# A change to a kernel

A Trainium2 kernel in raw Bass. Each change is traced through the code before it is run; then its result is given, and at the end why.

## The inputs

From the reference program:

~~~python
D_MODEL = 1024
BATCH = 1
SEQ = 512
DEPTH = 2
D_MIX = D_MODEL
RET_HEADS = 8
RET_DK = 64
RET_DV = 64
RET_CHUNK = 128
ROPE_BASE = 10000.0
NSA_HEADS = 8
NSA_KV_HEADS = 2
NSA_GROUP = NSA_HEADS // NSA_KV_HEADS
NSA_DH = 64
CMP_BLOCK = 32
CMP_STRIDE = 16
CMP_HIDDEN = 4 * NSA_DH
SLC_BLOCK = 64
SLC_TOPN = 16
WINDOW = 512
Q_BLOCK = 128
D_FF = 2816
CONV_WIDTH = 3
RMS_EPS = 1e-6
SEL_FORCE = 1e3
NEG_INF = -1e30
IN_SPLITS = (RET_HEADS * RET_DK, RET_HEADS * RET_DK, RET_HEADS * RET_DV, RET_HEADS * RET_DV, NSA_HEADS * NSA_DH, 6 * NSA_KV_HEADS * NSA_DH, 3 * NSA_HEADS)
IN_COLS = 2 * RET_HEADS * RET_DK + 2 * RET_HEADS * RET_DV + NSA_HEADS * NSA_DH + 6 * NSA_KV_HEADS * NSA_DH + 3 * NSA_HEADS
kernel_name = 'hybrid_retnet_nsa_convffn_sandwich'
_drawn_inputs = setup_inputs
def setup_inputs(seed: int = 0) -> dict:
    key = jax.random.key(seed)
    ks = jax.random.split(key, 24)
    nrm = lambda k, shape, s: jax.random.normal(k, shape, jnp.float32) * s
    gain = lambda k: 1.0 + 0.05 * jax.random.normal(k, (DEPTH, D_MODEL), jnp.float32)
    L = CMP_BLOCK * NSA_DH
    return {
        'x': nrm(ks[0], (BATCH, SEQ, D_MODEL), 1.0),
        'ln_mix_pre': gain(ks[1]),
        'ln_mix_post': gain(ks[2]),
        'ln_ffn_pre': gain(ks[3]),
        'ln_ffn_post': gain(ks[4]),
        'w_in': nrm(ks[5], (DEPTH, D_MODEL, IN_COLS), D_MODEL ** -0.5),
        'w_out': nrm(ks[6], (DEPTH, D_MIX, D_MODEL), D_MIX ** -0.5),
        'cmp_k_pos': nrm(ks[7], (DEPTH, CMP_BLOCK, NSA_DH), 0.1),
        'cmp_k_w1': nrm(ks[8], (DEPTH, L, CMP_HIDDEN), L ** -0.5),
        'cmp_k_b1': nrm(ks[9], (DEPTH, CMP_HIDDEN), 0.01),
        'cmp_k_w2': nrm(ks[10], (DEPTH, CMP_HIDDEN, NSA_DH), CMP_HIDDEN ** -0.5),
        'cmp_k_b2': nrm(ks[11], (DEPTH, NSA_DH), 0.01),
        'cmp_v_pos': nrm(ks[12], (DEPTH, CMP_BLOCK, NSA_DH), 0.1),
        'cmp_v_w1': nrm(ks[13], (DEPTH, L, CMP_HIDDEN), L ** -0.5),
        'cmp_v_b1': nrm(ks[14], (DEPTH, CMP_HIDDEN), 0.01),
        'cmp_v_w2': nrm(ks[15], (DEPTH, CMP_HIDDEN, NSA_DH), CMP_HIDDEN ** -0.5),
        'cmp_v_b2': nrm(ks[16], (DEPTH, NSA_DH), 0.01),
        'ffn_w_up': nrm(ks[17], (DEPTH, D_MODEL, 2 * D_FF), D_MODEL ** -0.5),
        'ffn_conv_w': nrm(ks[18], (DEPTH, CONV_WIDTH, 2 * D_FF), CONV_WIDTH ** -0.5),
        'ffn_conv_b': nrm(ks[19], (DEPTH, 2 * D_FF), 0.01),
        'ffn_w_down': nrm(ks[20], (DEPTH, D_FF, D_MODEL), D_FF ** -0.5),
    }
def setup_inputs(seed=0):
    import zlib
    import numpy as np
    out = dict(_drawn_inputs(seed))
    spreads = {}
    factors = {'cmp_k_pos': 6.716,
     'cmp_k_b1': 64.0,
     'cmp_k_b2': 64.0,
     'cmp_v_b1': 8.0,
     'cmp_v_b2': 4.471,
     'ffn_conv_b': 4.197}
    for name, (base, spread) in spreads.items():
        noise = np.random.default_rng([zlib.crc32(name.encode()), seed]).standard_normal(out[name].shape)
        drawn = base * np.exp(spread * noise) if base else spread * noise
        out[name] = jnp.asarray(drawn.astype(out[name].dtype))
    for name, factor in factors.items():
        out[name] = (out[name] * factor).astype(out[name].dtype)
    return out
~~~

## The kernel

This version passes the check below. Parts that the changes do not touch are left out, as marked.

~~~python
from contextlib import ExitStack
import numpy as np
import concourse.bass as bass
from concourse import mybir
F32 = mybir.dt.float32
F32R = mybir.dt.float32r
BF16 = mybir.dt.bfloat16
ACT = mybir.ActivationFunctionType
ALU = mybir.AluOpType
AXX = mybir.AxisListType.X
P = 128
DEPTH, SEQ, D = 2, 512, 1024
T = SEQ // P
KD = D // P
RH, DK = 8, 64
NH, NKV, DH = 8, 2, 64
G = NH // NKV
CB, CS = 32, 16
NC = (SEQ - CB) // CS + 1
NCP = 32
HID = 4 * DH
FF = 2816
KF = FF // P
# ... lines 24 to 29 left out
CW = 1024
RING = 4
# ... lines 32 to 40 left out
C_UP = C_WO + 8
C_DN = C_UP + 2 * KF
NCH = C_DN + KF
# ... lines 44 to 48 left out
O_DE = O_BD + P
O_ID = O_DE + 4
O_CA = O_ID + P
O_CM = O_CA + P
O_II = O_CM + T * NCP
NCONST = O_II + P // 2
# ... lines 55 to 59 left out
NPAR = Q_CV + 2 * KF * 4
# ... lines 61 to 66 left out
def build(nc, x_in, wstream, gains, pars, b2v_in, consts, x_out):
    ctx = ExitStack()
    with ctx:
        def sb(name, shape, dt=F32, stack=ctx):
            return stack.enter_context(nc.sbuf_tensor(name, shape, dt))
        sems = {}
        def sem(name, per_layer, start=0):
            s = ctx.enter_context(nc.semaphore(name))
            sems[name] = (s, per_layer, start)
            return s
        def upto(s, layer, count):
            per, start = next((n, f) for q, n, f in sems.values() if q is s)
            assert count + start > 0, s
            return layer * per + (count + start)
        const = sb("const", [P, NCONST])
# ... lines 82 to 85 left out
        act_hi = sb("act_hi", [P, KD, SEQ], F32R)
        act_lo = sb("act_lo", [P, KD, SEQ], F32R)
        raw = sb("raw", [P, RING, CW])
        w_hi = sb("w_hi", [P, RING, CW], F32R)
        w_lo = sb("w_lo", [P, RING, CW], F32R)
# ... lines 91 to 112 left out
        VS = sb("VS", [P, T, 2 * NKV, 2 * DH], F32R)
# ... lines 114 to 138 left out
            zs = sb("zs", [P, 16, 2, NKV * NCP], F32R, ret)
            hraw = sb("hraw", [P, HID], F32, ret)
            hid = sb("hid", [P, 2, 2, NKV * NCP], F32, ret)
        with ExitStack() as att:
            pt_h = sb("pt_h", [P, 2, G * P], F32R, att)
            pt_l = sb("pt_l", [P, 2, G * P], F32R, att)
            E = sb("E", [P, EB, G, SEQ], F32, att)
            QS = sb("QS", [P, NH, SEQ], F32R, att)
            KH = sb("KH", [P, 2 * NKV, SEQ], F32R, att)
            KL = sb("KL", [P, 2 * NKV, SEQ], F32R, att)
            o_a = sb("o_a", [DH, G * P], F32, att)
            o_f = sb("o_f", [P, 2, P], F32, att)
            cE = sb("cE", [P, T * NKV * G, NCP], F32, att)
# ... lines 152 to 157 stand in the diff
        nsin = const[:, O_NSIN:O_DM].rearrange("p (t f) -> p t f", t=T)
        dmask = const[:, O_DM:O_XI].rearrange("p (h c) -> p h c", h=RH)
        xi = const[:, O_XI:O_ZE].rearrange("p (a c) -> p a c", a=4)
        zeta = const[:, O_ZE:O_BD]
        bdiag = const[:, O_BD:O_DE]
        decay = const[:, O_DE:O_ID]
        ident = const[:, O_ID:O_CA]
        fold = const[:, O_II:NCONST]
        r32 = lambda ap: ap.bitcast(F32)
        AHEAD = 8
        raw_loaded = [sem(f"raw_loaded{s}", 16 * len(range(s, NCH, RING))) for s in range(RING)]
# ... lines 169 to 175 stand in the diff
        par_loaded = sem("par_loaded", 48)
        sq_done = sem("sq_done", 24, start=1)
        rstd_step = sem("rstd_step", 48, start=1)
        h_ready = sem("h_ready", 8, start=1)
        h_turned = sem("h_turned", 8)
        act_h = sem("act_h", 16)
        act_l = sem("act_l", 16)
        x_step = sem("x_step", 24, start=13)
        t_done = sem("t_done", 15)
        rot_step = sem("rot_step", 32, start=1)
        rv_ready = sem("rv_ready", 4)
        th_ready = sem("th_ready", 4)
# ... lines 188 to 239 left out
        oa_done = sem("oa_done", T * NKV)
        of_done = sem("of_done", 2 * T * NKV)
        oh_done = sem("oh_done", T * NKV)
        ol_done = sem("ol_done", T * NKV)
        wo_done = sem("wo_done", 6)
        cv0 = sem("cv0", 2 * KF)
        cv_step = sem("cv_step", 4 * KF, start=AHEAD)
        gelu_done = sem("gelu_done", KF)
        g_ready = sem("g_ready", KF, start=1)
        gh = sem("gh", KF)
        gl = sem("gl", KF)
        dn_done = sem("dn_done", T - 1)
# ... lines 252 to 257 stand in the diff
        query_tile = lambda v: (T - 1 - v // NKV, v % NKV)
        ITEMS = []
        UNIT_ITEMS = []
        for n, (i, g, b) in enumerate(UNITS):
            at = len(ITEMS)
            ITEMS += [(n, n // 2, j) for j in range(i + 1)]
            if b == 1:
                ITEMS.append((None, n // 2, 0))
            UNIT_ITEMS.append(range(at, len(ITEMS)))
        assert len(ITEMS) == NI
        FIRST_OF_V = {v: min(k for k, it in enumerate(ITEMS) if it[1] == v) for v in range(T * NKV)}
        LAST_OF_V = {v: max(k for k, it in enumerate(ITEMS) if it[1] == v) for v in range(T * NKV)}
        last_turn = lambda n: max(k for k, it in enumerate(ITEMS) if it[0] == n)
        E_AT, E_AFTER, last_user, slot, room = [], [], {}, -1, 0
        for n, (i, g, b) in enumerate(UNITS):
            width = P * (i + 1)
            if room < width or 2 * width > SEQ:
                slot, room, after = (slot + 1) % EB, SEQ, last_user.get((slot + 1) % EB)
            E_AT.append((slot, SEQ - room))
# ... lines 277 to 302 left out
        for what in MID_NORMS:
            RS_MID[what], SQ_MID[what] = rs, sq
            rs, sq = (rs + 3, sq + 2) if what[0] == "post" else (rs + 2, sq + 1)
        def slot_free(eng, s, layer, c):
            before = c - RING if c >= RING else max(range(c, NCH, RING)) - NCH
            eng.wait_ge(s, layer * NCH + (before + 1 + RING))
        def chunk_used(eng, layer, c):
            eng.wait_ge(w_used, layer * NCH + (c + 1 + RING))
        def tile_done(eng, layer, done, block_no, t, last_chunk):
            if t < T - 1:
                eng.wait_ge(done, upto(done, layer, (T - 1) * block_no + t + 1))
            else:
                chunk_used(eng, layer, last_chunk)
# ... lines 316 to 325 stand in the diff
                    sp.dma_start(raw[:, s, :], wstream[layer, c]).then_inc(raw_loaded[s], 16)
                else:
                    sp.wait_ge(lo_ready, layer * NCH + quad * RING + (s + 1))
                    sp.dma_start(raw[:, s, :], wstream[layer, quad * RING + s]).then_inc(raw_loaded[s], 16)
            with sp.Fori(0, DEPTH) as l:
                for c in range(RING):
                    load(l, c, c)
                sp.wait_ge(x_step, upto(x_step, l, 0))
                sp.dma_start(par[:], pars[l]).then_inc(par_loaded, 16)
                sp.dma_start(b2v[:], b2v_in[l, 0:1, :].broadcast_to([NCP, DH])).then_inc(par_loaded, 16)
                sp.dma_start(g_rest[:].rearrange("p a d -> p (a d)"),
                             gains[l, 1:2, :].broadcast_to([P, 3 * D])).then_inc(par_loaded, 16)
                with sp.Fori(1, C_UP // RING) as quad:
                    for s in range(RING):
                        load(l, None, s, quad)
                sp.wait_ge(h_ready, upto(h_ready, l, 4))
                sp.dma_start(g_mix_pre[:], gains[l + 1, 0:1, 0:D].broadcast_to([P, D]))\
                    .then_inc(mixpre_loaded, 16)
                with sp.Fori(C_UP // RING, NCH // RING) as quad:
# ... lines 345 to 348 left out
            for t in range(T):
                sp.wait_ge(x_step, upto(x_step, DEPTH - 1, 12 + 3 * (t + 1)))
                sp.dma_start(x_out[t * P:(t + 1) * P, :], x[:, t, :]).then_inc(stored, 16)
            sp.wait_ge(stored, 16 * T)
            sp.wait_ge(mixpre_loaded, 16 * (DEPTH + 1))
        @block.gpsimd
        def _(pool):
# ... lines 356 to 362 left out
            def split_lo(layer, c):
                s = c % RING
                pool.wait_ge(hi_ready, upto(hi_ready, layer, c + 1))
                slot_free(pool, w_used, layer, c)
                nc.gpsimd.tensor_tensor(w_lo[:, s, :], raw[:, s, :], r32(w_hi[:, s, :]), ALU.subtract)\
                    .then_inc(lo_ready, 1)
            def split_lo_quad(layer, quad):
                for s in range(RING):
                    pool.wait_ge(hi_ready, layer * NCH + quad * RING + (s + 1))
                    pool.wait_ge(w_used, layer * NCH + quad * RING + (s + 1))
                    nc.gpsimd.tensor_tensor(w_lo[:, s, :], raw[:, s, :], r32(w_hi[:, s, :]),
# ... lines 374 to 389 left out
            with pool.Fori(0, DEPTH) as l:
# ... lines 391 to 393 left out
                with pool.Fori(1, C_F0 // RING) as quad:
# ... lines 395 to 406 left out
                def scale(n, p):
                    i = UNITS[n][0]
                    slot, col = E_AT[n]
                    heads = slice(2 * p, 2 * p + 2)
# ... lines 411 to 420 left out
                def out_rest(v):
                    i, g = query_tile(v)
                    dst = (slice(None), slice(4 + 2 * g, 6 + 2 * g), slice(i * P, (i + 1) * P))
                    pool.wait_ge(oh_done, upto(oh_done, l, v + 1))
                    nc.gpsimd.tensor_tensor(act_lo[dst], o_f[:], r32(act_hi[dst]), ALU.subtract).then_inc(ol_done, 1)
# ... lines 426 to 445 left out
                with pool.Fori(C_UP // RING + 1, NCH // RING) as quad:
# ... lines 447 to 452 left out
        def _(act):
            def hi(layer, c):
                s = c % RING
                act.wait_ge(raw_loaded[s], upto(raw_loaded[s], layer, 16 * (c // RING + 1)))
                slot_free(act, w_used, layer, c)
                nc.scalar.activation(w_hi[:, s, :], raw[:, s, :], ACT.Copy).then_inc(hi_ready, 1)
            def hi_quad(layer, quad, s):
                act.wait_ge(raw_loaded[s], layer * sems[f"raw_loaded{s}"][1] + quad * 16 + 16)
                act.wait_ge(w_used, layer * NCH + quad * RING + (s + 1))
                nc.scalar.activation(w_hi[:, s, :], raw[:, s, :], ACT.Copy).then_inc(hi_ready, 1)
            def square_pre(layer, t, sq):
                act.wait_ge(sq_done, upto(sq_done, layer, sq))
                nc.scalar.activation(junk[:], x[:, t, :], ACT.Square, scale=D ** -0.5,
                                     accum_out=sq_sum[:, sq:sq + 1]).then_inc(sq_done, 1)
            def square_post(layer, t, sq):
                for half in range(2):
                    act.wait_ge(sq_done, upto(sq_done, layer, sq + half))
                    nc.scalar.activation(junk[:, 0:512], bank[:, t + 4 * half, :], ACT.Square, scale=D ** -0.5,
                                         accum_out=sq_sum[:, sq + half:sq + half + 1]).then_inc(sq_done, 1)
            def act_halves(layer, n, t):
                act.wait_ge(h_turned, upto(h_turned, layer, n + 1))
                for k2 in range(2):
                    nc.scalar.activation(act_hi[:, 4 * k2:4 * k2 + 4, t * P:(t + 1) * P],
# ... lines 476 to 484 stand in the diff
                    if t:
                        act_halves(l, t - 1, t - 1)
                act_halves(l, T - 1, T - 1)
                for blk in range(5):
                    for c in range(4 * blk + 4, 4 * blk + 8):
                        hi(l, c)
                    if blk == 2:
                        for t in range(T):
                            tile_done(act, l, t_done, 2, t, 11)
                            nc.scalar.activation(rv[:, t, :], bank[:, 4 + t, :], ACT.Copy).then_inc(rv_ready, 1)
                    if blk == 3:
                        for t in range(T):
# ... lines 497 to 500 left out
                    if blk == 4:
                        for t in range(T):
                            tile_done(act, l, t_done, 4, t, 19)
                            nc.scalar.activation(
                                VS[:, t, :, 0:DH], bank[:, 4 + t, 0:4 * DH].rearrange("p (a d) -> p a d", a=4),
                                ACT.Copy).then_inc(vg_act, 1)
                            nc.scalar.activation(gate[:, t, :], bank[:, 4 + t, 4 * DH:NTV], ACT.Tanh, scale=0.5)\
                                .then_inc(vg_act, 1)
                def turned_copies(n):
                    for m, dst in ((0, qT), (1, kT)):
# ... lines 511 to 513 left out
                        nc.scalar.activation(dst[:].rearrange("p a c -> p (a c)"), bank[:, 2 + m, :], ACT.Copy)\
# ... lines 515 to 520 left out
                def z_round(s):
# ... lines 522 to 524 left out
                    nc.scalar.activation(zs[:, :, 0, :], zf[:].rearrange("p m g c -> p m (g c)"), ACT.Copy)\
# ... lines 526 to 551 left out
                for half in range(2):
                    nc.scalar.activation(KcH[half * DH:(half + 1) * DH, :], kcf[:], ACT.Copy).then_inc(kc_h, 1)
                act.wait_ge(vc_f, upto(vc_f, l, 1))
                nc.scalar.activation(VcS[:, :, 0:DH], vcf[:], ACT.Copy).then_inc(vc_h, 1)
                act.wait_ge(y_step, upto(y_step, l, 8))
                for f in range(2):
                    hi(l, C_F2 + f + 2)
                    chunk_used(act, l, C_F2 + f)
                    for g in range(NKV):
                        for half in range(2):
                            nc.scalar.activation(KH[half * DH:(half + 1) * DH, 2 * f + g, :],
                                                 bank[g * DH:(g + 1) * DH, 2 + f, :], ACT.Copy).then_inc(k_h, 1)
# ... lines 564 to 575 left out
                for f in range(4):
                    hi(l, C_F2 + f + 4)
                    chunk_used(act, l, C_F2 + 2 + f)
                    for m in range(2):
                        nc.scalar.activation(QS[m * DH:(m + 1) * DH, 2 * f + m, :],
                                             bank[m * DH:(m + 1) * DH, Q_BANK[f], :], ACT.Copy).then_inc(q_h, 1)
# ... lines 582 to 585 left out
                for n in range(T):
                    act.wait_ge(y_turned, upto(y_turned, l, n + 1))
                    nc.scalar.activation(act_hi[:, 0:4, n * P:(n + 1) * P],
                                         bank[:, Y_BANK[n], :].rearrange("p (k c) -> p k c", k=4),
                                         ACT.Copy).then_inc(y_h, 1)
                def p_round(k):
                    rows = NCP if ITEMS[k][0] is None else P
# ... lines 593 to 595 left out
                    nc.scalar.activation(pt_h[0:rows, k % 2, :], bank[0:rows, 3 + k % 3, :], ACT.Copy)\
                        .then_inc(pth, 1)
                def out_first(v):
# ... lines 599 to 601 left out
                    nc.scalar.activation(o_a[:], bank[0:DH, 6 + v % 2, :], ACT.Copy).then_inc(oa_done, 1)
                def out_round(v):
                    i, g = query_tile(v)
                    act.wait_ge(of_done, upto(of_done, l, 2 * v + 2))
                    nc.scalar.activation(act_hi[:, 4 + 2 * g:6 + 2 * g, i * P:(i + 1) * P], o_f[:], ACT.Copy)\
# ... lines 607 to 629 left out
                        square_pre(l, t, SQ_MID[what, t])
                    else:
                        act_halves(l, 4 + t, t)
                hi(l, C_UP + 3)
                def conv_first(it, p, s):
                    act.wait_ge(w_used, l * NCH + it * RING + (C_UP + 2 * p + s + 1 + RING))
                    act.wait_ge(g_ready, l * KF + it * 2 + 1)
                    col = it * 2 + (s * KF + p)
                    w2 = par[:, Q_CV:Q_CV + 8 * KF].rearrange("p (n q) -> p n q", q=4)
                    nc.scalar.activation(cv[:, p, s, :], bank[:, 2 * p + s, :], ACT.Identity,
                                         bias=w2[:, bass.ds(col, 1), 3], scale=w2[:, bass.ds(col, 1), 2])\
                        .then_inc(cv0, 1)
                def gelu(it, p):
# ... lines 643 to 661 stand in the diff
                    tile_done(act, l, dn_done, 0, t, NCH - 1)
                    square_post(l, t, SQ_POST2(t))
        @block.vector
        def _(dve):
            def minus(out, a, b):
                return nc.vector.tensor_tensor(out, a, b, ALU.subtract)
            def normalise(layer, n, t, gain, rs, col):
                if n % 4 >= 2:
                    dve.wait_ge(h_turned, upto(h_turned, layer, n - 1))
                dve.wait_ge(rstd_step, upto(rstd_step, layer, rs + 2))
                nc.vector.scalar_tensor_tensor(out=h[:, t % 2, :], in0=x[:, t, :], scalar=rstd[:, col:col + 1],
                                               in1=gain, op0=ALU.mult, op1=ALU.mult).then_inc(h_ready, 1)
            def act_rests(layer, n, t):
                for k2 in range(2):
                    dve.wait_ge(act_h, upto(act_h, layer, 2 * n + k2 + 1))
                    minus(act_lo[:, 4 * k2:4 * k2 + 4, t * P:(t + 1) * P],
                          bank[:, t + 4 * k2, :].rearrange("p (k c) -> p k c", k=4),
                          r32(act_hi[:, 4 * k2:4 * k2 + 4, t * P:(t + 1) * P])).then_inc(act_l, 1)
            def add_branch(layer, base, t, gain, rs, col):
                dve.wait_ge(x_step, upto(x_step, layer, base))
                dve.wait_ge(rstd_step, upto(rstd_step, layer, rs + 3))
                for half in range(2):
                    cols = slice(512 * half, 512 * half + 512)
                    nc.vector.scalar_tensor_tensor(out=mix[:, cols], in0=bank[:, t + 4 * half, :],
                                                   scalar=rstd[:, col:col + 1], in1=gain[:, cols],
                                                   op0=ALU.mult, op1=ALU.mult).then_inc(x_step, 1)
                dve.wait_ge(x_step, upto(x_step, layer, base + 2))
                nc.vector.tensor_tensor(x[:, t, :], x[:, t, :], mix[:], ALU.add).then_inc(x_step, 1)
            dve.sem_inc(cv_step, AHEAD)
# ... lines 691 to 697 stand in the diff
            with dve.Fori(0, DEPTH) as l:
                dve.wait_ge(mixpre_loaded, upto(mixpre_loaded, l, 16))
                for t in range(T):
                    normalise(l, t, t, g_mix_pre[:], RS_PRE1(t), 4 * t)
# ... lines 702 to 707 stand in the diff
                    tmp = rtmp[:].rearrange("p (h a f) -> p h a f", h=RH, a=2)
                    wide = lambda tab: tab[:, t, :].unsqueeze(1).broadcast_to([P, RH, DK // 2])
                    tile_done(dve, l, t_done, m, t, 4 * m + 3)
                    nc.vector.tensor_tensor(
                        dst[:, t, :].rearrange("p (h f) -> p h f", f=DK // 2),
                        bank[:, b, :].rearrange("p (h f) -> p h f", f=DK // 2),
                        cos[:, t, :].unsqueeze(1).broadcast_to([P, 2 * RH, DK // 2]), ALU.mult)\
                        .then_inc(rot_step, 1)
                    dve.wait_ge(rot_step, upto(rot_step, l, at))
                    nc.vector.tensor_tensor(tmp[:, :, 0, :], src[:, :, 1, :], wide(nsin), ALU.mult)\
                        .then_inc(rot_step, 1)
                    nc.vector.tensor_tensor(tmp[:, :, 1, :], src[:, :, 0, :], wide(sin), ALU.mult)\
# ... lines 720 to 730 left out
                for t in range(T):
                    dve.wait_ge(vg_act, upto(vg_act, l, 2 * t + 2))
                    minus(VS[:, t, :, DH:2 * DH], bank[:, 4 + t, 0:4 * DH].rearrange("p (a d) -> p a d", a=4),
                          r32(VS[:, t, :, 0:DH])).then_inc(vg_dve, 1)
# ... lines 735 to 792 left out
                def z_build(s):
# ... lines 794 to 798 left out
                    for half in range(2):
                        rows = slice(half * DH, (half + 1) * DH)
                        for g in range(NKV):
                            src = bank[g * DH:(g + 1) * DH, s, :].rearrange("p (c m a) -> p m a c", m=8, a=2)
                            for m8 in range(2):
                                pos = par[rows, Q_POS + 16 * s + 8 * m8:Q_POS + 16 * s + 8 * m8 + 8]
                                nc.vector.tensor_tensor(
                                    zf[rows, 8 * m8:8 * m8 + 8, g, 0:NC], src[:, :, half, m8:m8 + NC],
                                    pos.unsqueeze(2).broadcast_to([DH, 8, NC]), ALU.add).then_inc(z_step, 1)
                def z_rest(s):
                    dve.wait_ge(z_step, upto(z_step, l, 1 + 8 * (s + 1)))
                    dve.wait_ge(z_h, upto(z_h, l, s + 1))
                    minus(zs[:, :, 1, :], zf[:].rearrange("p m g c -> p m (g c)"), r32(zs[:, :, 0, :])).then_inc(z_l, 1)
# ... lines 812 to 840 left out
                for half in range(2):
                    minus(KcL[half * DH:(half + 1) * DH, :], kcf[:], r32(KcH[0:DH, :])).then_inc(kc_l, 1)
                dve.wait_ge(vc_h, upto(vc_h, l, 1))
                minus(VcS[:, :, DH:2 * DH], vcf[:], r32(VcS[:, :, 0:DH])).then_inc(vc_l, 1)
                l = nc.snap(l, engines=[mybir.EngineType.DVE], donate=False)
                for f in range(2):
                    for g in range(NKV):
                        for half in range(2):
                            if g + half == 0:
                                dve.wait_ge(k_h, upto(k_h, l, 4 * (f + 1)))
                            rows = slice(half * DH, (half + 1) * DH)
                            minus(KL[rows, 2 * f + g, :], bank[g * DH:(g + 1) * DH, 2 + f, :],
                                  r32(KH[rows, 2 * f + g, :])).then_inc(k_l, 1)
# ... lines 854 to 870 left out
                for f in range(4):
                    for m in range(2):
                        if m == 0:
                            dve.wait_ge(q_h, upto(q_h, l, 2 * (f + 1)))
                        minus(QS[(1 - m) * DH:(2 - m) * DH, 2 * f + m, :], bank[m * DH:(m + 1) * DH, Q_BANK[f], :],
                              r32(QS[m * DH:(m + 1) * DH, 2 * f + m, :])).then_inc(q_l, 1)
# ... lines 877 to 883 left out
                def y_rest(n):
                    dve.wait_ge(y_h, upto(y_h, l, n + 1))
                    minus(act_lo[:, 0:4, n * P:(n + 1) * P], bank[:, Y_BANK[n], :].rearrange("p (k c) -> p k c", k=4),
                          r32(act_hi[:, 0:4, n * P:(n + 1) * P])).then_inc(y_l, 1)
                for n in range(T):
                    y_rest(n)
                def p_rest(k):
                    rows = NCP if ITEMS[k][0] is None else P
                    dve.wait_ge(pth, upto(pth, l, k + 1))
                    minus(pt_l[0:rows, k % 2, :], bank[0:rows, 3 + k % 3, :], r32(pt_h[0:rows, k % 2, :]))\
# ... lines 894 to 915 left out
                for a in range(2):
                    last = nc.vector.tensor_tensor(
                        cE[:, a * 16:a * 16 + 16, :], bank[:, 6 + a, :].rearrange("p (r c) -> p r c", c=NCP),
                        c_stat[:, a * 16:a * 16 + 16].unsqueeze(2).broadcast_to([P, 16, NCP]), ALU.subtract)
                last.then_inc(c_step, 1)
# ... lines 921 to 937 left out
                    if k < NI:
                        p_rest(k)
                    for z in heads_at(k):
                        maxima(z)
                    if k - 3 in LAST_OF_V.values():
                        out_sum(ITEMS[k - 3][1])
                for what, t in DVE_MID:
                    if what == "post":
                        add_branch(l, 3 * t, t, g_rest[:, 0, :], RS_MID[what, t], 4 * t + 1)
                    elif what == "pre":
                        dve.wait_ge(x_step, upto(x_step, l, 3 * t + 3))
                        normalise(l, 4 + t, t, g_rest[:, 1, :], RS_MID[what, t], 4 * t + 2)
# ... lines 950 to 956 stand in the diff
                            y = cv[:, p, s, :]
                            u = bank[:, 2 * p + s, :]
                            dve.wait_ge(cv0, l * (2 * KF) + it * 4 + (2 * p + s + 1))
                            nc.vector.scalar_tensor_tensor(
                                out=y[:, 1:SEQ], in0=u[:, 0:SEQ - 1], scalar=taps[:, bass.ds(col, 1), 1],
                                in1=y[:, 1:SEQ], op0=ALU.mult, op1=ALU.add).then_inc(cv_step, 1)
                            dve.wait_ge(cv_step, l * (4 * KF) + it * 8 + (4 * p + 2 * s + 1 + AHEAD))
                            nc.vector.scalar_tensor_tensor(
                                out=y[:, 2:SEQ], in0=u[:, 0:SEQ - 2], scalar=taps[:, bass.ds(col, 1), 0],
                                in1=y[:, 2:SEQ], op0=ALU.mult, op1=ALU.add).then_inc(cv_step, 1)
                        dve.wait_ge(cv_step, l * (4 * KF) + it * 8 + (4 * p + 4 + AHEAD))
# ... lines 968 to 976 stand in the diff
        def _(pe):
            mm = nc.tensor.matmul
            def arrived(layer, c):
                pe.wait_ge(lo_ready, upto(lo_ready, layer, c + 1))
            def passes(a, b):
                return ((a[0], b[0]), (a[0], b[1]), (a[1], b[0]))
            def turn_h(layer, n, t):
                pe.wait_ge(h_ready, upto(h_ready, layer, n + 1))
                for k in range(KD):
                    last = nc.tensor.transpose(bank[:, t + 4 * (k // 4), (k % 4) * P:(k % 4 + 1) * P],
                                               h[:, t % 2, k * P:(k + 1) * P], ident)
                last.then_inc(h_turned, 1)
            def token_block(layer, first, width, b0, done, before, by_tile=False, turn=None):
                order = [(c, t) for t in range(T) for c in range(4)] if by_tile else \
                        [(c, t) for c in range(4) for t in range(T)]
                for c, t in order:
# ... lines 993 to 996 left out
                    for kk in range(2):
                        k = 2 * c + kk
                        s = (first + c) % RING
                        cols = slice(kk * width, (kk + 1) * width)
                        rows = (act_hi[:, k, t * P:(t + 1) * P], act_lo[:, k, t * P:(t + 1) * P])
                        w = (w_hi[:, s, cols], w_lo[:, s, cols])
                        for n, (a, b) in enumerate(passes(rows, w)):
                            last = mm(bank[:, b0 + t, 0:width], a, b, start=(k == 0 and n == 0),
                                      stop=(k == KD - 1 and n == 2))
                    if t == T - 1:
                        last.then_inc(w_used, 1)
                    elif c == 3:
                        last.then_inc(done, 1)
            def feature_tile(layer, c, b):
                s = c % RING
                arrived(layer, c)
                for k in range(KD):
                    cols = slice(k * P, (k + 1) * P)
                    for n, (a, v) in enumerate(passes((w_hi[:, s, cols], w_lo[:, s, cols]),
                                                      (act_hi[:, k, :], act_lo[:, k, :]))):
# ... lines 1017 to 1023 stand in the diff
                    pe.wait_ge(x_step, upto(x_step, l, 3 * (t + 1) - 12))
                    turn_h(l, t, t)
                turn_pre1(0)
                def before_t(blk):
                    def f(c, t):
                        if c:
                            return
                        if blk == 0:
                            pe.wait_ge(act_l, upto(act_l, l, 2 * t + 2))
                        if blk == 1:
                            pe.wait_ge(act_l, upto(act_l, l, 8))
                        if blk == 2:
                            pe.wait_ge(rot_step, upto(rot_step, l, 4 * t + 3))
# ... lines 1037 to 1046 left out
                def turn_qk(n):
# ... lines 1048 to 1053 left out
                    for m, src in ((0, qr), (1, kr)):
                        for a in range(4):
                            last = nc.tensor.transpose(bank[:, 2 + m, a * P:(a + 1) * P],
                                                       src[:, n, a * P:(a + 1) * P], ident)
                        last.then_inc(qk_turned, 1)
                def scores(n):
# ... lines 1060 to 1064 left out
                    for hd in range(RH):
                        rows = slice((hd % 2) * DK, (hd % 2 + 1) * DK)
                        last = mm(bank[:, 4 + hd % 2, (hd // 2) * P:(hd // 2 + 1) * P],
                                  kT[rows, hd // 2, :], qT[rows, hd // 2, :], start=True, stop=True)
                        if hd >= RH - 2:
                            last.then_inc(st_done, 1)
                def ret_out(n):
                    if n:
                        pe.wait_ge(state_step, upto(state_step, l, 3 * n - 2))
                    if n < T - 1:
                        pe.wait_ge(vz_ready, upto(vz_ready, l, n + 1))
                        for a in range(4):
                            last = mm(bank[:, 7, a * P:(a + 1) * P], kr[:, n, a * P:(a + 1) * P],
                                      vz[:, a * P:(a + 1) * P], start=True, stop=True)
                        last.then_inc(kv_done, 1)
# ... lines 1080 to 1084 left out
                    for a in range(4):
                        if n:
                            mm(bank[:, 6, a * P:(a + 1) * P], qxT[:, a, :], state[:, a, :], start=True,
                               stop=False, skip_group_check=True)
                        for m in range(2):
                            hd = 2 * a + m
                            last = mm(bank[:, 6, hd * DK:(hd + 1) * DK], stm[:, hd, :],
                                      rv[:, n, hd * DK:(hd + 1) * DK], start=(n == 0), stop=True,
                                      skip_group_check=True)
                    last.then_inc(ro_done, 1)
                def first_layer(s, c):
# ... lines 1096 to 1101 left out
                    for kk in range(4):
                        k = 4 * j + kk
                        cols = slice(kk * HID, (kk + 1) * HID)
                        z = zs[:, k].rearrange("p a c -> p (a c)")
                        mm(bank[:, s, 0:HID], z, w_hi[:, c % RING, cols], start=(k == 0), stop=False)
                        last = mm(bank[:, s, 0:HID], z, w_lo[:, c % RING, cols], start=False, stop=(k == 15))
                    last.then_inc(w_used, 1)
                def turn_hidden(s):
                    pe.wait_ge(hraw_ready, upto(hraw_ready, l, s + 1))
                    for m in range(2):
                        last = mm(bank[:, s, HID + m * 64:HID + (m + 1) * 64], hraw[:, m * P:(m + 1) * P], fold,
                                  start=True, stop=True)
                    last.then_inc(hid_turned, 1)
# ... lines 1115 to 1130 left out
                def second_layer():
                    pe.wait_ge(hid_ready, upto(hid_ready, l, 4))
                    w2 = par[:, Q_W2:Q_B2K].rearrange("p (s m d) -> p s m d", s=2, m=2)
                    for m in range(2):
                        last = mm(bank[0:DH, 0, KC_AT:KC_AT + NKV * NCP], w2[:, 0, m, :], hid[:, 0, m, :],
                                  start=(m == 0), stop=(m == 1))
                    last.then_inc(kc_done, 1)
                    for g in range(NKV):
                        for m in range(2):
                            last = mm(bank[0:NCP, 1, KC_AT + g * DH:KC_AT + (g + 1) * DH],
                                      hid[:, 1, m, g * NCP:(g + 1) * NCP], w2[:, 1, m, :],
                                      start=(m == 0), stop=(m == 1))
                    last.then_inc(vc_done, 1)
                def head_scores(z):
# ... lines 1145 to 1156 left out
                    mm(bank[:, z % 3, P * i:P * (i + 1)], ident_b[:], causal_b[:], start=True, stop=False,
                       skip_group_check=True)
                    mm(dst, q, KH[:, 2 * b + g, 0:P * (i + 1)], start=False, stop=False, skip_group_check=True)
                    mm(dst, q, KL[:, 2 * b + g, 0:P * (i + 1)], start=False, stop=True,
                       skip_group_check=True).then_inc(s_done, 1)
                def compressed_scores(f):
                    if f == 0:
                        pe.wait_ge(kc_l, upto(kc_l, l, 2))
                        pe.wait_ge(y_step, upto(y_step, l, 7))
                        for a in range(2):
                            mask = cmask_b[:, 2 * a * NCP:(2 * a + 2) * NCP].rearrange("p (t c) -> p t c", t=2)
                            mm(bank[:, 6 + a, :], ident_b[:], mask.unsqueeze(2).broadcast_to([P, 2, NH, NCP]),
                               start=True, stop=False, skip_group_check=True)
                    pe.wait_ge(q_l, upto(q_l, l, 2 * (f + 1)))
                    for t in range(T):
                        for hd in (2 * f, 2 * f + 1):
# ... lines 1173 to 1175 left out
                            for m, key in enumerate((KcH, KcL)):
                                last = mm(bank[:, 6 + t // 2, at:at + NCP], q, key[:, g * NCP:(g + 1) * NCP],
                                          start=False, stop=(m == 1), skip_group_check=True)
                        if f == 3 and t % 2:
                            last.then_inc(cs_done, 1)
# ... lines 1181 to 1199 left out
                for n in range(T):
# ... lines 1201 to 1204 left out
                    for a in range(4):
                        last = nc.tensor.transpose(bank[:, Y_BANK[n], a * P:(a + 1) * P],
                                                   qr[:, n, a * P:(a + 1) * P], ident)
                    last.then_inc(y_turned, 1)
                compressed_scores(3)
                def turn_p(k):
# ... lines 1211 to 1215 left out
                    if n is None:
                        pe.wait_ge(c_step, upto(c_step, l, 9))
                        for r in range(G):
                            last = nc.tensor.transpose(bank[0:NCP, 3 + k % 3, r * P:(r + 1) * P],
                                                       cE[:, query_tile(v)[0] * NH + v % NKV * G + r, :], ident)
                    else:
                        for r in range(G):
                            if j == 0:
                                pe.wait_ge(p_scaled, upto(p_scaled, l, G * n + r + 1))
                            last = nc.tensor.transpose(bank[:, 3 + k % 3, r * P:(r + 1) * P],
                                                       E[:, E_AT[n][0], r, E_AT[n][1] + j * P:E_AT[n][1] + (j + 1) * P], ident)
                    last.then_inc(pt_done, 1)
                def product(k):
# ... lines 1229 to 1236 left out
                    if n is None:
                        pe.wait_ge(vc_l, upto(vc_l, l, 1))
                        g = v % NKV
                        w, rows = VcS[:, g, :], NCP
                    else:
                        i, g, b = UNITS[n]
                        w, rows = VS[:, j, 2 * b + g, :], P
                    pe.wait_ge(ptl, upto(ptl, l, k + 1))
                    mm(o, w, pt_h[0:rows, k % 2, :], start=first, stop=False)
                    mm(o, w, pt_l[0:rows, k % 2, :], start=False, stop=(k == LAST_OF_V[v])).then_inc(pv_done, 1)
# ... lines 1247 to 1254 left out
                for half in range(2):
                    def before(c, t, half=half):
                        if half == 0 and t == 0 and c == 0:
                            pe.wait_ge(e_done, upto(e_done, l, G * NU))
                            pe.wait_ge(ptl, upto(ptl, l, NI))
                        if half == 0 and t == 0 and c == 2:
# ... lines 1261 to 1265 left out
                    token_block(l, C_WO + 4 * half, 512, 4 * half, wo_done, before, by_tile=(half == 1),
                                turn=turn_done if half else None)
# ... lines 1268 to 1270 left out
                def up_tile(s, first, end):
                    for k in range(KD):
                        cols = slice(k * P, (k + 1) * P)
                        for n, (a, v) in enumerate(passes((w_hi[:, s, cols], w_lo[:, s, cols]),
                                                          (act_hi[:, k, first:end], act_lo[:, k, first:end]))):
                            last = mm(bank[:, s, first:end], a, v, start=(k == 0 and n == 0),
                                      stop=(k == KD - 1 and n == 2))
                    return last
                early = SEQ - P
                turn_next(1)
                turn_next(2)
                pe.wait_ge(act_l, upto(act_l, l, 14))
                for s in range(3):
                    arrived(l, C_UP + s)
                    up_tile(s, 0, early)
                    if s == 1:
                        turn_next(3)
                pe.wait_ge(act_l, upto(act_l, l, 16))
                for s in range(3):
                    up_tile(s, early, SEQ).then_inc(w_used, 1)
                arrived(l, C_UP + 3)
                up_tile(3, 0, SEQ).then_inc(w_used, 1)
                with pe.Fori(1, KF // 2) as it:
                    for s in range(RING):
# ... lines 1295 to 1314 stand in the diff
                        last.then_inc(dn_done, 1)
def _constants():
    f = np.float32
    out = np.zeros((P, NCONST), f)
    inv = f(1.0) / f(10000.0) ** np.linspace(0.0, 1.0, DK // 2, dtype=f)
    ang = (np.arange(SEQ, dtype=f)[:, None] * inv[None, :]).astype(f)
    tab = lambda a: a.astype(f).reshape(T, P, DK // 2).transpose(1, 0, 2).reshape(P, -1)
    out[:, O_COS:O_SIN], out[:, O_SIN:O_NSIN], out[:, O_NSIN:O_DM] = tab(np.cos(ang)), tab(np.sin(ang)), tab(-np.sin(ang))
    log_g = np.log(f(1.0) - f(2.0) ** (f(-5.0) - np.arange(RH, dtype=f))).astype(f)
    i = np.arange(P, dtype=f)
    diff = i[None, :] - i[:, None]
    scale = f(DK ** -0.5)
    dm = np.where(diff >= 0, np.exp(np.maximum(diff, 0)[None] * log_g[:, None, None]), 0).astype(f)
# ... lines 1328 to 1333 left out
    out[:, O_DE:O_ID] = np.repeat(np.exp(P * log_g).astype(f).reshape(4, 2), DK, axis=1).T
    out[:, O_ID:O_CA] = np.eye(P, dtype=f)
    out[:, O_CA:O_CM] = np.where(np.arange(P)[None, :] <= np.arange(P)[:, None], 0, NEG)
    tok = np.arange(SEQ).reshape(T, P).T[:, :, None]
# ... lines 1338 to 1341 left out
def _stream(w_in, w_out, kw1, vw1, w_up, w_down):
# ... lines 1343 to 1346 left out
    def feature(c, w):
        st[:, c] = w.reshape(DEPTH, KD, P, P).transpose(0, 2, 1, 3).reshape(DEPTH, P, CW)
# ... lines 1349 to 1362 left out
    for half in range(2):
        token(C_WO + 4 * half, w_out[:, :, half * 512:(half + 1) * 512])
    for n in range(KF):
        feature(C_UP + 2 * n, w_up[:, :, n * P:(n + 1) * P])
        feature(C_UP + 2 * n + 1, w_up[:, :, FF + n * P:FF + (n + 1) * P])
    st[:, C_DN:] = w_down.reshape(DEPTH, KF, P, D)
    return st
def _parameters(kpos, vpos, kb1, vb1, kw2, vw2, kb2, conv_w, conv_b):
    out = np.zeros((DEPTH, P, NPAR), np.float32)
    for s, pos in enumerate((kpos, vpos)):
        out[:, :, Q_POS + 16 * s:Q_POS + 16 * s + 16] = pos.reshape(DEPTH, 16, P).transpose(0, 2, 1)
    for s, b in enumerate((kb1, vb1)):
        out[:, :, Q_B1 + 2 * s:Q_B1 + 2 * s + 2] = b.reshape(DEPTH, 2, P).transpose(0, 2, 1)
    for s, w in enumerate((kw2, vw2)):
# ... lines 1377 to 1379 left out
    out[:, :, Q_CV:] = taps.reshape(DEPTH, 4, 2 * KF, P).transpose(0, 3, 2, 1).reshape(DEPTH, P, -1)
    return out
def kernel(x, ln_mix_pre, ln_mix_post, ln_ffn_pre, ln_ffn_post, w_in, w_out, cmp_k_pos, cmp_k_w1, cmp_k_b1,
# ... lines 1383 to 1391 left out
    arrays = {
        "x_in": a(x).reshape(SEQ, D),
# ... lines 1394 to 1398 left out
        "consts": _constants(),
# ... lines 1400 to 1403 left out
    x_out = nc.dram_tensor("x_out", (SEQ, D), F32, kind="ExternalOutput").ap()
    build(nc, **args, x_out=x_out)
    r = run_bass_kernel_spmd(nc, [arrays], core_ids=[0])
    return r.results[0]["x_out"].reshape(1, SEQ, D)
~~~

## The check

Each version is built for the chip and then run in the instruction-level simulator with its race detector on. The run must end, and the outputs must be finite and agree with the reference within bounds. A version can fail by a data race, a semaphore race, a deadlock, NaN or inf, wrong values, a read of memory that it has not written, or a refusal by the build. The simulator fills memory that was never written with NaN and refuses most reads of bytes that still belong to an earlier tile.

## Change 1, to the kernel above

~~~diff
--- before.py
+++ after.py
@@ -152,6 +152,8 @@
         with ExitStack() as ffn:
             gff = sb("gff", [P, KF, SEQ], F32, ffn)
             cv = sb("cv", [P, 2, 2, SEQ], F32, ffn)
+            g_hi = sb("g_hi", [P, 2, SEQ], F32R, ffn)
+            g_lo = sb("g_lo", [P, 2, SEQ], F32R, ffn)
         bank = ctx.enter_context(nc.psum_tensor("bank", [P, 8, 512], F32))
         cos = const[:, O_COS:O_SIN].rearrange("p (t f) -> p t f", t=T)
         sin = const[:, O_SIN:O_NSIN].rearrange("p (t f) -> p t f", t=T)
@@ -169,7 +171,9 @@
         hi_ready = sem("hi_ready", NCH)
         lo_ready = sem("lo_ready", NCH, start=RING)
         w_used = sem("w_used", NCH, start=RING)
-        const_loaded = sem("const_loaded", 0)
+        x_loaded = [sem(f"x_loaded{t}", 0) for t in range(T)]
+        masks_loaded = sem("masks_loaded", 0)
+        tables_loaded = sem("tables_loaded", 0)
         const_cast = sem("const_cast", 0)
         half_set = sem("half_set", 0)
         mixpre_loaded = sem("mixpre_loaded", 16)
@@ -252,6 +256,8 @@
         stored = sem("stored", 0)
         Y_BANK = (5, 3, 4, 5)
         KC_AT = HID + 2 * NKV * NCP
+        ff_hi = lambda k: g_hi[:, k, :] if k < 2 else act_hi[:, (k - 2) % KD, :]
+        ff_lo = lambda k: g_lo[:, k, :] if k < 2 else act_lo[:, (k - 2) % KD, :]
         Q_BANK = (4, 5, 3, 4)
         EARLY_HEADS = {1: (0, 1), 2: (2, 3, 4), 3: (5, 6, 7)}
         UNITS = [(i, g, b) for i in reversed(range(T)) for g in range(NKV) for b in range(2)]
@@ -316,10 +322,12 @@
         block = ctx.enter_context(nc.Block())
         @block.sync
         def _(sp):
-            sp.dma_start(const[:], consts).then_inc(const_loaded, 16)
-            for t in range(T):
-                sp.dma_start(x[:, t, :], x_in[t * P:(t + 1) * P, :]).then_inc(const_loaded, 16)
+            sp.dma_start(x[:, 0, :], x_in[0:P, :]).then_inc(x_loaded[0], 16)
             sp.dma_start(g_mix_pre[:], gains[0, 0:1, 0:D].broadcast_to([P, D])).then_inc(mixpre_loaded, 16)
+            sp.dma_start(const[:, O_ID:NCONST], consts[:, O_ID:NCONST]).then_inc(masks_loaded, 16)
+            for t in range(1, T):
+                sp.dma_start(x[:, t, :], x_in[t * P:(t + 1) * P, :]).then_inc(x_loaded[t], 16)
+            sp.dma_start(const[:, 0:O_ID], consts[:, 0:O_ID]).then_inc(tables_loaded, 16)
             def load(layer, c, s, quad=None):
                 if quad is None:
                     slot_free(sp, lo_ready, layer, c)
@@ -476,9 +484,9 @@
                                          bank[:, t + 4 * k2, :].rearrange("p (k c) -> p k c", k=4),
                                          ACT.Copy).then_inc(act_h, 1)
             act.sem_inc(sq_done, 1)
-            act.wait_ge(const_loaded, 16 * (1 + T))
             with act.Fori(0, DEPTH) as l:
                 for t in range(T):
+                    act.wait_ge(x_loaded[t], 16)
                     act.wait_ge(x_step, upto(x_step, l, 3 * (t + 1) - 12))
                     square_pre(l, t, SQ_PRE1(t))
                     hi(l, t)
@@ -643,19 +651,23 @@
                     act.wait_ge(cv_step, l * (4 * KF) + it * 8 + (4 * p + 2 + AHEAD))
                     nc.scalar.activation(cv[:, p, 0, :], cv[:, p, 0, :], ACT.Gelu_apprx_tanh)\
                         .then_inc(gelu_done, 1)
-                with act.Fori(0, KF // 2) as it:
+                def ff_round(k):
+                    act.wait_ge(g_ready, upto(g_ready, l, k + 1))
+                    nc.scalar.activation(ff_hi(k), gff[:, k, :], ACT.Copy).then_inc(gh, 1)
+                def conv_step(it):
                     for p in range(2):
                         for s in range(2):
                             conv_first(it, p, s)
                             hi_quad(l, it + (C_UP // RING + 1), 2 * p + s)
                         gelu(it, p)
-                for k in range(KF):
-                    if k >= KD:
-                        act.wait_ge(w_used, upto(w_used, l, C_DN + k - KD + 1))
-                    else:
-                        act.wait_ge(w_used, upto(w_used, l, C_DN))
-                    act.wait_ge(g_ready, upto(g_ready, l, k + 1))
-                    nc.scalar.activation(act_hi[:, k % KD, :], gff[:, k, :], ACT.Copy).then_inc(gh, 1)
+                with act.Fori(0, KF // 2 - 1) as it:
+                    conv_step(it)
+                ff_round(0)
+                ff_round(1)
+                conv_step(KF // 2 - 1)
+                for k in range(2, KF):
+                    act.wait_ge(w_used, upto(w_used, l, C_DN + max(k - 1 - KD, 0)))
+                    ff_round(k)
                     if C_DN + k + RING - 3 < NCH and k >= 3:
                         hi(l, C_DN + k + RING - 3)
                 for t in range(T):
@@ -691,7 +703,7 @@
             for s in (rot_step, h_ready, g_ready):
                 dve.sem_inc(s, 1)
             dve.sem_inc(x_step, 13)
-            dve.wait_ge(const_loaded, 16 * (1 + T))
+            dve.wait_ge(masks_loaded, 16)
             nc.vector.tensor_copy(ident_b[:], ident).then_inc(const_cast, 1)
             nc.vector.tensor_copy(causal_b[:], const[:, O_CA:O_CM]).then_inc(const_cast, 1)
             nc.vector.tensor_copy(cmask_b[:], const[:, O_CM:O_II]).then_inc(const_cast, 1)
@@ -702,6 +714,7 @@
                     if t:
                         act_rests(l, t - 1, t - 1)
                 act_rests(l, T - 1, T - 1)
+                dve.wait_ge(tables_loaded, 16)
                 def rotate(m, dst, t, b):
                     at = 16 * m + 4 * t
                     src = bank[:, b, :].rearrange("p (h a f) -> p h a f", h=RH, a=2)
@@ -950,7 +963,10 @@
                     else:
                         act_rests(l, 4 + t, t)
                 taps = par[:, Q_CV:Q_CV + 8 * KF].rearrange("p (n q) -> p n q", q=4)
-                with dve.Fori(0, KF // 2) as it:
+                def ff_rest(k):
+                    dve.wait_ge(gh, upto(gh, l, k + 1))
+                    minus(ff_lo(k), gff[:, k, :], r32(ff_hi(k))).then_inc(gl, 1)
+                def conv_step(it):
                     for p in range(2):
                         for s in range(2):
                             col = it * 2 + (s * KF + p)
@@ -968,9 +984,13 @@
                         dve.wait_ge(gelu_done, l * KF + it * 2 + (p + 1))
                         nc.vector.tensor_tensor(gff[:, bass.ds(it * 2 + p, 1), :].rearrange("p a c -> p (a c)"),
                                                 cv[:, p, 0, :], cv[:, p, 1, :], ALU.mult).then_inc(g_ready, 1)
-                for k in range(KF):
-                    dve.wait_ge(gh, upto(gh, l, k + 1))
-                    minus(act_lo[:, k % KD, :], gff[:, k, :], r32(act_hi[:, k % KD, :])).then_inc(gl, 1)
+                with dve.Fori(0, KF // 2 - 1) as it:
+                    conv_step(it)
+                ff_rest(0)
+                ff_rest(1)
+                conv_step(KF // 2 - 1)
+                for k in range(2, KF):
+                    ff_rest(k)
                 for t in range(T):
                     add_branch(l, 12 + 3 * t, t, g_rest[:, 2, :], RS_POST2(t), 4 * t + 3)
         @block.tensor
@@ -1017,7 +1037,7 @@
                         last = mm(bank[:, b, :], a, v, start=(k == 0 and n == 0), stop=(k == KD - 1 and n == 2))
                 last.then_inc(w_used, 1)
             pe.sem_inc(w_used, RING)
-            pe.wait_ge(const_loaded, 16 * (1 + T))
+            pe.wait_ge(masks_loaded, 16)
             pe.wait_ge(const_cast, 3)
             with pe.Fori(0, DEPTH) as l:
                 def turn_pre1(t):
@@ -1295,20 +1315,30 @@
                         pe.wait_ge(lo_ready, l * NCH + it * RING + (C_UP + s + 1 + RING))
                         pe.wait_ge(cv_step, l * (4 * KF) + it * 8 + (2 * s + 2))
                         up_tile(s, 0, SEQ).then_inc(w_used, 1)
-                pe.wait_ge(cv_step, upto(cv_step, l, 4 * KF))
-                head = [(k, t) for k in range(KF - RING) for t in range(T)]
-                tail = [(k, t) for t in range(T) for k in range(KF - RING, KF)]
-                for k, t in head + tail:
+                def down(k, t, half):
                     s = (C_DN + k) % RING
                     if t == 0:
                         arrived(l, C_DN + k)
                         pe.wait_ge(gl, upto(gl, l, k + 1))
-                    rows = (act_hi[:, k % KD, t * P:(t + 1) * P], act_lo[:, k % KD, t * P:(t + 1) * P])
-                    for half in range(2):
-                        cols = slice(512 * half, 512 * half + 512)
-                        for n, (a, b) in enumerate(passes(rows, (w_hi[:, s, cols], w_lo[:, s, cols]))):
-                            last = mm(bank[:, t + 4 * half, :], a, b, start=(k == 0 and n == 0),
-                                      stop=(k == KF - 1 and n == 2))
+                    rows = (ff_hi(k)[:, t * P:(t + 1) * P], ff_lo(k)[:, t * P:(t + 1) * P])
+                    cols = slice(512 * half, 512 * half + 512)
+                    for n, (a, b) in enumerate(passes(rows, (w_hi[:, s, cols], w_lo[:, s, cols]))):
+                        last = mm(bank[:, t + 4 * half, :], a, b, start=(k == 0 and n == 0),
+                                  stop=(k == KF - 1 and n == 2))
+                    return last
+                for k in range(2):
+                    for t in range(T):
+                        down(k, t, 1)
+                pe.wait_ge(cv_step, upto(cv_step, l, 4 * KF))
+                for k in range(2):
+                    for t in range(T):
+                        last = down(k, t, 0)
+                    last.then_inc(w_used, 1)
+                head = [(k, t) for k in range(2, KF - RING) for t in range(T)]
+                tail = [(k, t) for t in range(T) for k in range(KF - RING, KF)]
+                for k, t in head + tail:
+                    down(k, t, 0)
+                    last = down(k, t, 1)
                     if t == T - 1:
                         last.then_inc(w_used, 1)
                     elif k == KF - 1:
~~~

### Trace

1. The diff, hunk by hunk.
   - `g_hi` and `g_lo`, `[P, 2, SEQ]` F32R, join the `ffn` stack after `gff` and `cv`.
   - `const_loaded` becomes `x_loaded[0..3]`, `masks_loaded` and `tables_loaded`.
   - `ff_hi(k)`/`ff_lo(k)` choose `g_*` for k < 2, otherwise `act_*` slot `(k - 2) % KD`.
   - The SP engine reorders its first DMAs and splits `const` at `O_ID`.
   - ACT waits `x_loaded[t]` per tile. Its conv loop runs 10 trips, then `ff_round(0)`, `ff_round(1)`, `conv_step(10)`, then k = 2..21 with a new `w_used` count.
   - DVE waits `masks_loaded` before the casts and `tables_loaded` before the rotation. Its FFN is reordered like ACT's.
   - PE waits `masks_loaded`. Down chunks 0 and 1 run half 1 (banks 4-7) before the `cv_step` wait, and half 0 after it.

2. Space. `ffn` holds gff 22·512·4 = 45056 B, cv 8192 B, and now 4096 + 4096 B, so 61440 B. `att` without `E` holds 4096 + 4096 + 16384 + 8192 + 8192 + 2048 + 1024 + 4096 = 48128 B, plus 8192·EB. With EB = 2 that is 64512 B. EB and the other stacks stand in left-out lines, so the total cannot be formed; the growth is 8 KiB inside one overlay.

3. Do the new buffers overwrite live attention data? The first write is `ff_round(0)`, which waits on `g_ready`. That follows conv trips, whose up matmuls come after all attention products on PE and after `act_l` of the second norm. That norm consumes the attention output, so the visible attention readers are finished. Writers of the next layer's overlays are partly unseen. The visible rotation waits on next-layer PE work, and the Trainium skill states that matmuls start and complete in program order, so the down reads of `g_*` precede it.

4. Split loads. DVE casts read `ident`, `O_CA:O_CM` and `O_CM:O_II`, all inside `O_ID:NCONST`. PE's `ident` and `fold` (`O_II:NCONST`) lie there too, behind `pe.wait_ge(masks_loaded, 16)`. Each semaphore has one DMA and a wait for the full 16, so no partial count can mislead a waiter.
   - Does `normalise` read `x[:, t]` too early? It waits `rstd_step`, which is derived from the square that ACT issues after `act.wait_ge(x_loaded[t], 16)`. The lines that compute rstd are left out, but the value needs that square.
   - `cos` and `nsin` are read after `dve.wait_ge(tables_loaded, 16)`.
   - Other tables (`zeta`, `xi`, `decay`, `dmask`) may have readers on other engines, unseen. Retention inputs come after token block 2, where PE's `rot_step` wait at 4t+3 follows DVE's tables wait, so work on those results inherits the order. A remaining `const_loaded` wait elsewhere would be an undefined name, and the diff removes all three printed ones.

5. Conv split, by counts. The old loop ran `it` = 0..10. The new one runs 0..9 and then 10 as an integer. With `it` = 10, p = 1: the product goes to gff row 21, and col = 20 + (22 + 1) = 43 is the last of 44. `hi_quad` at it = 10 covers chunks C_UP+44..47, which is C_DN..C_DN+3, as before.

6. Does the interleaving deadlock? After ten trips, ACT's `ff_round(0)` waits `g_ready` for one product, and `ff_round(1)` for two; DVE made both in trip 0. DVE's `ff_rest(0)` waits `gh` 1, which ACT posts without needing `conv_step(10)` from DVE. Then `conv_first(10, ...)` waits `g_ready` of 20 products, produced by DVE's loop before `ff_rest`. PE's final up tiles, it = 10, wait for cv_step of trip 9 only. PE's down(0) waits for chunk C_DN's lo, whose hi is issued in `conv_step(10)`; of PE, that step needs only up tiles, already earlier in PE's queue. The cycle does not form.

7. Banks. Half 1 writes banks 4-7 while `conv_step(10)` reads banks `2 * p + s`, 0..3. The last earlier readers of 4-7 are the norm copies, finished by `pe.wait_ge(act_l, upto(act_l, l, 16))`, and `square_post` and `add_branch`, which precede them. Half 0 waits `upto(cv_step, l, 4 * KF)`. The last tap on each bank posts this, and ACT's read precedes it through `cv0`. Each bank gets one `start` at k = 0, n = 0 over all 512 columns, so the zero-region rule is kept.

8. Chunk release. Chunks 0 and 1 are read twice, and `w_used` is raised once each, on `down(k, 3, 0)`, after the half-1 reads in PE's order. Head runs 2..17 and tail 18..21, one increment each at t = 3, so 22 in all. `dn_done` still rides on half 1 of k = 21 for t = 0..2, after its half 0.

9. Slot reuse, the suspicious count. For k = 2..9 the wait is `upto(w_used, l, C_DN)`: all up reads of `act_*` are done. For k = 10, slot 0 was last used by k = 2, so chunk C_DN+2 must be used, count C_DN+3. The printed wait gives C_DN + 10 - 1 - 8 = C_DN+1, two short. Is this a race against PE's reads of k = 2?

10. Look at ACT's own neighbours. At k = 9, `hi(l, C_DN + k + RING - 3)` is `hi(l, C_DN + 10)`, whose `slot_free` waits for chunk C_DN+6, count C_DN+7. That comes before `ff_round(10)` on the same queue. In general iteration k-1 has demanded count C_DN+k-3, while reuse needs C_DN+k-7. At k = 21, the hi of k = 20 has waited C_DN+18 and reuse needs C_DN+14. The weak wait is thus covered by the `hi` line. DVE's write to `act_lo` inherits it through `gh`.

11. Does that `hi` wait stall for ever? At k it needs chunks through k-3 used; PE's down(k-3) needs `gl` k-2, from rounds ACT has already issued. For k = 3, chunk 0 needs the half-0 pass, hence all of cv_step, which ACT finished feeding in `conv_step(10)`; DVE's product waits gelu, already issued. Tail k = 21 needs head chunks through 17 only.

12. Operand legality. `g_hi` is written F32R by an ACT Copy and `g_lo` F32R by DVE subtract, the same dtypes as `act_*`. Matmul slices `ff_hi(k)[:, t * P:(t + 1) * P]` are 128 columns from partition 0. Both buffers are fully written for k = 0, 1 before `gl` lets PE read them.

13. Weighing. The riskiest access is ACT's overwrite of `act_hi` slot `(k - 2) % KD` at k ≥ 10 under a wait two counts short; the preceding `hi(l, C_DN + k + RING - 3)` closes it through `slot_free`. The remaining doubt is unseen readers of `const` and unseen overlay writes. A pass is the forecast.

Verdict before the run: it passes the check (chance of passing: 86 in 100).

### Result

The version passed the check.

## Why change 1 passed

A near version failed with a semaphore race:

~~~text
SemaphoreRace: Activation (I-8245) waits for semaphore $107 x_loaded >= 16, which can be met by SP (I-52) (incremented it to 16) and also by SP (I-57) (incremented it to 64): on hardware the wait may pass after either.
~~~

From that version to this one:

~~~diff
--- before.py
+++ after.py
@@ -172,5 +172,5 @@
         lo_ready = sem("lo_ready", NCH, start=RING)
         w_used = sem("w_used", NCH, start=RING)
-        x_loaded = sem("x_loaded", 0)
+        x_loaded = [sem(f"x_loaded{t}", 0) for t in range(T)]
         masks_loaded = sem("masks_loaded", 0)
         tables_loaded = sem("tables_loaded", 0)
@@ -323,9 +323,9 @@
         @block.sync
         def _(sp):
-            sp.dma_start(x[:, 0, :], x_in[0:P, :]).then_inc(x_loaded, 16)
+            sp.dma_start(x[:, 0, :], x_in[0:P, :]).then_inc(x_loaded[0], 16)
             sp.dma_start(g_mix_pre[:], gains[0, 0:1, 0:D].broadcast_to([P, D])).then_inc(mixpre_loaded, 16)
             sp.dma_start(const[:, O_ID:NCONST], consts[:, O_ID:NCONST]).then_inc(masks_loaded, 16)
             for t in range(1, T):
-                sp.dma_start(x[:, t, :], x_in[t * P:(t + 1) * P, :]).then_inc(x_loaded, 16)
+                sp.dma_start(x[:, t, :], x_in[t * P:(t + 1) * P, :]).then_inc(x_loaded[t], 16)
             sp.dma_start(const[:, 0:O_ID], consts[:, 0:O_ID]).then_inc(tables_loaded, 16)
             def load(layer, c, s, quad=None):
@@ -487,5 +487,5 @@
             with act.Fori(0, DEPTH) as l:
                 for t in range(T):
-                    act.wait_ge(x_loaded, 16 * (t + 1))
+                    act.wait_ge(x_loaded[t], 16)
                     act.wait_ge(x_step, upto(x_step, l, 3 * (t + 1) - 12))
                     square_pre(l, t, SQ_PRE1(t))
~~~

The easiest place to break was the split of one load semaphore into several. DMAs issued from one queue are not ordered in completion, and the Trainium skill's DMA page says that two DMAs in flight on one semaphore can meet a wait before the earlier one has landed.

The near version kept one `x_loaded` for all four tiles and waited `act.wait_ge(x_loaded, 16 * (t + 1))`. At t = 0 that is `>= 16`. The message says that SP (I-52) can meet it by raising the count to 16, and that SP (I-57) can too, having raised it to 64. The four increments of 16 sum to 64, so I-57 is likely the load of the last tile. A Fori repeats the wait in the second layer; the message names one instruction for it and does not say which trip.

Here each tile has `sem(f"x_loaded{t}", 0)`, one DMA adding 16, and `act.wait_ge(x_loaded[t], 16)`. Only that DMA can meet the wait, in either layer. `masks_loaded` and `tables_loaded` also have one DMA each.

The other risk, `act_hi` reuse from k = 10, is closed by `hi(l, C_DN + k + RING - 3)`, whose `slot_free` demands more than the explicit wait.

On a chip. No chip run of this version is shown, and a pass in the simulator leaves that open.

The trace in hindsight. The forecast was right. Step 4 decided it: "Each semaphore has one DMA and a wait for the full 16" is exactly what the near version lacked. Steps 9 and 10 recount correctly: at k = 10 the explicit wait gives C_DN+1, reuse needs C_DN+3, and the `hi` issued at k = 9 waits for C_DN+7.

Step 6 holds in "PE's final up tiles, it = 10, wait for cv_step of trip 9 only": PE's loop is `pe.Fori(1, KF // 2)` and its wait at it = 10 is `it * 8 + (2 * s + 2)`, less AHEAD = 8, which is 72 + 2s + 2, the taps of trip 9.

Steps 2, 3 and 4 rested partly on left-out lines; the pass settles for the simulator that space sufficed and no unseen reader raced.

To carry over. When one load semaphore is split so that consumers can start earlier, check that each in-flight DMA whose arrival is awaited separately has its own semaphore, unless the increments that a wait does not count are ordered after that wait or after the increments that it counts, since partial counts on a shared one can otherwise be met by another DMA's increments.
